# A change to a kernel

A Trainium2 kernel in raw Bass. Each change is traced through the code before it is run; then its result is given, and at the end why.

## The inputs

From the reference program:

~~~python
D_MODEL = 1024
BATCH = 1
SEQ = 512
DEPTH = 1
D_MIX = D_MODEL
HEAD_DIM = 64
ATTN_HEADS = (D_MIX // 2) // HEAD_DIM
ATTN_DIM = ATTN_HEADS * HEAD_DIM
CONV_DIM = D_MIX - ATTN_DIM
CONV_K = 3
IDX_HEADS = 8
IDX_DIM = 64
IDX_SCALE = (IDX_DIM ** -0.5) * (IDX_HEADS ** -0.5)
TOPK_KEYS_MAX = 256
QUERY_BLOCK = 128
ROPE_THETA = 500000.0
ROPE_DIM = HEAD_DIM // 4
N_EXPERTS = 64
TOP_K_EXPERTS = 8
EXPERT_DIM = 256
SHARED_DIM = 256
ROUTED_SCALE = 2.5
DISPATCH_BLOCK = 128
EPS = 1e-6
IN_SPLITS = (CONV_DIM, CONV_DIM, CONV_DIM, ATTN_DIM, ATTN_DIM, ATTN_DIM,
             IDX_HEADS * IDX_DIM, IDX_DIM, IDX_HEADS)
IN_COLS = sum(IN_SPLITS)
DEPTH_2 = 2
CHUNK = 64
Q_BLOCK = 128
N_MIXERS = 2
N_A = (DEPTH_2 + 1) // 2
N_B = DEPTH_2 // 2
MLA_HEADS = 8
MLA_NOPE = 128
MLA_ROPE = 64
MLA_V = 128
MLA_Q_RANK = 384
MLA_KV_RANK = 256
MLA_IN = MLA_Q_RANK + MLA_KV_RANK + MLA_ROPE
ROPE_THETA_2 = 10000.0
DIFF_HEADS = 8
DIFF_HEAD_DIM = 64
DIFF_V = 2 * DIFF_HEAD_DIM
def setup_inputs(seed=0):
    out = dict(first_inputs(seed))
    for name, value in second_inputs(seed + 1).items():
        if name != "x":
            out[name + "_2"] = value
    return out
def setup_inputs(seed=0):
    import zlib
    import numpy as np
    out = dict(_drawn_inputs(seed))
    spreads = {}
    factors = {'q_norm_g': 8.0,
     'k_norm_g': 8.0,
     'kidx_norm_g': 5.12,
     'mla_g_q_2': 8.0,
     'mla_g_kv_2': 8.0,
     'diff_lam_k1_2': 2.908,
     'diff_lam_q2_2': 56.472,
     'diff_lam_k2_2': 200.0,
     'diff_g_sub_2': 70.75}
    for name, (base, spread) in spreads.items():
        noise = np.random.default_rng([zlib.crc32(name.encode()), seed]).standard_normal(out[name].shape)
        drawn = base * np.exp(spread * noise) if base else spread * noise
        out[name] = __import__('jax').numpy.asarray(drawn.astype(out[name].dtype))
    for name, factor in factors.items():
        out[name] = (out[name] * factor).astype(out[name].dtype)
    return out
~~~

## The kernel

This version passes the check below. Parts that the changes do not touch are left out, as marked.

~~~python
from contextlib import ExitStack
import numpy as np
import concourse.bass as bass
from concourse import mybir
ALU = mybir.AluOpType
ACT = mybir.ActivationFunctionType
AX_X = mybir.AxisListType.X
F32 = mybir.dt.float32
F32R = mybir.dt.float32r
I32 = mybir.dt.int32
P = 128
D = 1024
S = 512
DT = D // P
NB = S // P
# ... lines 16 to 24 left out
CW = 1024
RING = 4
# ... lines 27 to 47 left out
def tiles_of(ms, ks, per_chunk):
    flat = [(u, k, k == 0, k == ks - 1) for u in range(ms) for k in range(ks)]
    out = []
    if ks > per_chunk:
        for u in range(ms):
            for a in range(0, ks, per_chunk):
                out.append([(u, k, k - a, k == 0, k == ks - 1) for k in range(a, min(a + per_chunk, ks))])
        return out
    whole = per_chunk // ks * ks
    for a in range(0, len(flat), whole):
        out.append([(u, k, t, f, l) for t, (u, k, f, l) in enumerate(flat[a:a + whole])])
    return out
STREAM = [("in1", 14), ("cv0", 2), ("v1", 4), ("cv1", 10), ("wout1", 8), ("shared", 6), ("experts", 6 * E),
          ("mla_in", 6), ("uk", 2), ("uv0", 1), ("uq", 6), ("uv1", 1),
          ("mla_out", 8), ("up0", 44), ("down0", 24),
          ("dv", 8), ("diff_in", 16), ("diff_out", 8), ("up1", 44), ("down1", 24)]
CHUNK_AT, _at = {}, 0
for _n, _c in STREAM:
    CHUNK_AT[_n] = _at
    _at += _c
CHUNKS = -(-(_at + AHEAD) // RING) * RING
EXPERT0 = CHUNK_AT["experts"]
# ... lines 70 to 78 left out
def build(nc, wstream, wada, cvec, consts, cols, rbias, positions, wexp, wrouter, lists, xT, out, first=True, second=True):
    with ExitStack() as ctx:
        sems = {}
        def sem(name):
            if name not in sems:
                sems[name] = ctx.enter_context(nc.semaphore(name))
            return sems[name]
        counted = {}
        def tally(name, n):
            before = counted.get(name, 0)
            counted[name] = before + n
            return sem(name), before
# ... lines 91 to 93 left out
        wh = sb("wh", [P, RING, CW], F32R)
        wl = sb("wl", [P, RING, CW], F32R)
# ... lines 96 to 111 left out
        def place(name, shape, at, dt=F32):
            n = int(np.prod(shape[1:]))
            assert at + n <= ARENA, (name, at, n)
            return nc.alloc_sbuf_tensor_at(name, shape, dt, offset=ARENA_AT + 4 * at)
        ARENA_AT = nc.sbuf_base - 4 * ARENA
        PS = ctx.enter_context(nc.psum_tensor("PS", [P, 8, 512], F32))
# ... lines 118 to 130 left out
        split_high, split_done, chunk_used = sem("split_high"), sem("split_done"), sem("chunk_used")
        bank_free = [sem("bank_free0"), sem("bank_free1")]
        bank_free += bank_free
# ... lines 134 to 136 left out
        def landed(ci):
            if EXPERT0 <= ci < EXPERT1:
                j = ci - EXPERT0
                return eraw[:, ER_PLACE[j % ER], :], expert_arrived[j % ER // 2], j // ER + 1, ER
            r = ci if ci < EXPERT0 else ci - 6 * E
            return raw[:, r % RING, :], raw_arrived[r % RING], r // RING + 1, RING
        def expert_pair(j, ci):
            return (eraw[:, ER_PLACE[j]:ER_PLACE[j] + 2, :].rearrange("p c n -> p (c n)"),
                    wstream[bass.ds(ci, 2)].rearrange("c p n -> (c p n)").rearrange("(p n) -> p n", p=P))
        def split_act(act, ci, more=0):
            src, arrived, turn, ring = landed(ci)
            act.wait_ge(arrived, 16 * turn + more * 16 // ring)
            act.wait_ge(chunk_used, ci + 1 + more)
            nc.scalar.activation(wh[:, ci % RING, :], src, ACT.Copy).then_inc(split_high, 1)
        def split_dve(dve, ci, more=0):
            src = landed(ci)[0]
            dve.wait_ge(split_high, ci + 1 + more)
            nc.vector.tensor_tensor(wl[:, ci % RING, :], src, wh[:, ci % RING, :].bitcast(F32),
                                    ALU.subtract).then_inc(split_done, 1)
# ... lines 156 to 178 left out
        def _(sp):
# ... lines 180 to 194 left out
            if first:
# ... lines 196 to 198 left out
                for c in range(RING, 36):
                    sp.wait_ge(split_done, c + 1 - RING)
                    sp.dma_start(raw[:, c % RING, :], wstream[c]).then_inc(raw_arrived[c % RING], 16)
                    for n in range(4, 16):
                        if ADA_HOOK[n - 4] + 5 == c:
                            sp.wait_ge(ada_used, 12 + n - 3)
                            sp.dma_start(ada_w[:, n % 4, :], wada[16 + n]).then_inc(ada_in[n % 4], 16)
                    for n in ADA_AFTER.get(c, ()):
                        sp.wait_ge(ada_used, 12 + n)
                        if n == 16:
                            sp.wait_ge(sem("att_masked"), 17)
                        sp.dma_start(ada_l[:], wada[16 + n]).then_inc(ada_in[n % 4], 16)
        @stage("pool")
        def _(pool):
            pool.sem_inc(chunk_used, RING)
            pool.sem_inc(sem("more_used"), ER)
            pool.sem_inc(sem("more_xt"), 1)
            pool.sem_inc(sem("more_y"), 1)
            pool.sem_inc(sem("more_sent"), 2)
            pool.sem_inc(bank_free[0], 1)
            pool.sem_inc(bank_free[1], 1)
        @stage("act")
        def _(act):
            act.dma_start(TMI[:], positions).then_inc(sem("pos_in"), 16)
            act.dma_start(C[:], cols).then_inc(sem("consts_in"), 16)
            act.dma_start(csilb[:], cvec).then_inc(sem("c_in"), 16)
            act.wait_ge(sem("consts_in"), 32)
            nc.scalar.activation(csil[:], C[:, COL_AT["c"][0]:COL_AT["c"][0] + DT], ACT.Silu).then_inc(sem("csil"), 1)
            act.wait_ge(sem("c_in"), 16)
            nc.scalar.activation(csilb[:], csilb[:], ACT.Silu).then_inc(sem("csil"), 1)
        def first_splits():
            @stage("act")
            def _(act):
                for c in range(AHEAD):
                    split_act(act, c)
            @stage("dve")
            def _(dve):
                for c in range(AHEAD):
                    split_dve(dve, c)
        unit_at = [0]
        inner_at = [0]
        finished = {}
        passed_act, passed_pool = sem("passed_act"), sem("passed_pool")
        passed_pe = passed_dve = passed_sp = sem("passed")
        def three_pass(o, lh, ll, rh, rl, start, stop):
            nc.tensor.matmul(o, lh, rh, start=start, stop=False)
            nc.tensor.matmul(o, lh, rl, start=False, stop=False)
            return nc.tensor.matmul(o, ll, rh, start=False, stop=stop)
# ... lines 247 to 255 stand in the diff
            n = len(pattern)
            inner = [t[0] for tiles in pattern for t in tiles[:-1] if t[4]]
            for x, u in enumerate(inner):
                finished[u0 + u] = (unit_done, inner_at[0] + x + 1, len(inner))
            for c, tiles in enumerate(pattern):
                if tiles[-1][4]:
                    finished[u0 + tiles[-1][0]] = (chunk_used, c0 + c + 1 + RING, n)
            inner_at[0] += len(inner) * loops
            assert units % 2 == 0 or loops == 1
            assert loops == 1 or n % RING == 0
            last_of = {}
            for c, tiles in enumerate(pattern):
                for t in tiles:
                    if t[4]:
                        last_of.setdefault(c, []).append(t[0])
            def bank(u):
                return (u0 + u) % 2
            def read_bank(u, i):
                return bank(u) + 2 * (four and isinstance(i, int) and u in (2, 3))
            def looped(eng, body):
                if loops == 1:
                    body(0)
                elif four:
                    body(0)
                    with eng.Fori(1, loops) as i:
                        body(i)
                else:
                    with eng.Fori(0, loops) as i:
                        body(i)
            @stage("pe")
            def _(pe):
                if ready:
                    pe.wait_ge(*ready)
                def body(i):
                    for c, tiles in enumerate(pattern):
                        if k_ready and c < (4 if four else 2) and isinstance(i, int) and i == 0:
                            continue
                        ci = c0 + c
                        pe.wait_ge(split_done, i * n + (ci + 1))
                        for w, (u, k, t, f, l) in enumerate(tiles):
                            if late_pe and c == n - 1 and w == len(tiles) - 1:
                                late_pe(pe)
                            if f:
                                spare = four and isinstance(i, int) and i * units + u in (4, 5)
                                pe.wait_ge(bank_free[bank(u)], i * (units // 2) + ((u0 + u) // 2 + 1) - spare)
                            if rhs_u:
                                rh, rl = rhs_u(pe, u, k, i)
                            else:
                                rh, rl = rhs(k)
                            r = slice(t * P, t * P + P)
                            mm = three_pass(PS[:, bank(u), :], wh[:, ci % RING, r], wl[:, ci % RING, r], rh, rl, f, l)
                            if l and w < len(tiles) - 1:
                                mm.then_inc(unit_done, 1)
                        mm.then_inc(chunk_used, 1)
                        if extra_pe:
                            extra_pe(pe, c)
                def first_pair():
                    for c in range(2):
                        pe.wait_ge(split_done, c0 + c + 1)
                        pe.wait_ge(bank_free[bank(c)], (u0 + c) // 2 + 1)
                    for t in range(len(pattern[0])):
                        k_ready(pe, t)
                        rh, rl = rhs(t)
                        r = slice(t * P, t * P + P)
                        for c in range(2):
                            ci = c0 + c
                            mm = three_pass(PS[:, bank(c), :], wh[:, ci % RING, r], wl[:, ci % RING, r], rh, rl,
                                            t == 0, t == len(pattern[0]) - 1)
                            if t == len(pattern[0]) - 1:
                                mm.then_inc(chunk_used, 1)
                    if extra_pe:
# ... lines 327 to 346 stand in the diff
                if k_ready:
                    if four:
                        first_four()
                    else:
                        first_pair()
                    body(0)
                    if four and loops > 1:
                        body(1)
                    if loops > 1:
                        with pe.Fori(2 if four else 1, loops) as i:
                            body(i)
                else:
                    looped(pe, body)
            @stage("act")
            def _(act):
                for w in before:
                    if w[0] == "act":
                        act.wait_ge(*w[1:])
                def body(i):
                    for c in range(n):
                        if c >= already or not isinstance(i, int):
                            split_act(act, c0 + c + AHEAD, i * n)
                        if extra_act:
                            extra_act(act, c)
                        for u in last_of.get(c, ()):
                            evac_act(act, u, i, read_bank(u, i), u0 + u)
                looped(act, body)
            @stage("dve")
            def _(dve):
                for w in before:
                    if w[0] == "dve":
                        dve.wait_ge(*w[1:])
                def body(i):
                    for c in range(n):
                        if first_dve:
                            first_dve(dve, c)
                        if c >= already or not isinstance(i, int):
                            split_dve(dve, c0 + c + AHEAD, i * n)
                        if extra_dve:
                            extra_dve(dve, c, i)
                        for u in last_of.get(c, ()):
                            evac_dve(dve, u, i, read_bank(u, i), u0 + u)
                looped(dve, body)
            return u0
# ... lines 391 to 400 left out
        def layer_norm(per, eps, gain, bias, high=None, low=None, whole_before=None):
# ... lines 402 to 406 left out
            u0 = unit_at[0]
# ... lines 408 to 410 left out
            def evacuated(eng, u):
                eng.wait_ge(bank_free[(u0 + u) % 2], (u0 + u) // 2 + 2)
            def square(act, m):
# ... lines 414 to 419 left out
                elif m >= 2:
# ... lines 421 to 486 left out
            def evac_dve(dve, u, i, b_, g):
# ... lines 488 to 492 left out
                nc.vector.tensor_tensor(x(7), x(7), PS[:, b_, :], ALU.add).then_inc(bank_free[b_], 1)
# ... lines 494 to 562 left out
            hooks = dict(extra_pe=pe_hook, late_pe=pe_late, extra_act=act_hook, extra_dve=dve_hook)
            return hooks, (residual(8, scale=ALPHA)[0], evac_dve), finish
# ... lines 565 to 567 left out
        def attention(name, heads, maps, dv, score, values, oh, ol, mask, scale, E_, Pt, S2,
# ... lines 569 to 575 left out
            (s_ready, sr0), (masked, mk0) = tally("att_scores", M * n), tally("att_masked", M * n)
# ... lines 577 to 589 left out
            def _(pe):
# ... lines 591 to 625 left out
                for s in range(n + 3):
# ... lines 627 to 630 left out
                    elif s < n and s % 2 == 0:
# ... lines 632 to 720 left out
        def token_major(name, chunks, xh, xl, dst, extra_dve=None, extra_act=None, extra_pe=None, free=None, banks=(2, 3, 4, 5), ready=(),
                        k_ready=None, already=0):
            c0 = CHUNK_AT[name] if isinstance(name, str) else name[1]
            evac, e0 = tally("rows_read", NB)
            @stage("pe")
            def _(pe):
                for w in ready:
                    pe.wait_ge(*w)
                for c in range(chunks):
                    ci = c0 + c
                    pe.wait_ge(split_done, ci + 1)
                    for kk in range(2):
                        k = 2 * c + kk
                        if k_ready:
                            k_ready(pe, k)
                        for tb in range(NB):
                            r = slice(tb * P, tb * P + P)
                            w = slice(kk * 512, kk * 512 + 512)
                            mm = three_pass(PS[:, banks[tb], :], xh(k)[:, r], xl(k)[:, r],
                                            wh[:, ci % RING, w], wl[:, ci % RING, w], k == 0, k == 2 * chunks - 1)
                    mm.then_inc(chunk_used, 1)
# ... lines 742 to 744 left out
            def _(act):
                for c in range(chunks):
                    if c >= already:
                        split_act(act, c0 + c + AHEAD)
                    if extra_act:
                        extra_act(act, c)
                act.wait_ge(chunk_used, c0 + chunks + RING)
                if free:
                    act.wait_ge(*free)
                for tb in range(NB):
                    nc.scalar.activation(dst(tb), PS[:, banks[tb], :], ACT.Copy).then_inc(evac, 1)
            @stage("dve")
            def _(dve):
                for c in range(chunks):
                    if c >= already:
                        split_dve(dve, c0 + c + AHEAD)
                    if extra_dve:
                        extra_dve(dve, c)
            return (evac, e0 + NB)
        def plain(dst_of, units):
            def a(act, u, i, b, g):
                pass
            def d(dve, u, i, b, g):
                unit_wait(dve, g, i, units)
                nc.vector.tensor_scalar(dst_of(u, i), PS[:, b, :], 1.0, None, ALU.mult).then_inc(bank_free[b], 1)
            return a, d
        def residual(units, scale=None, gate=None):
            def a(act, u, i, b, g):
                pass
            def d(dve, u, i, b, g):
                unit_wait(dve, g, i, units)
                x = X[:, i * units + u, :]
                if gate is not None:
                    nc.vector.scalar_tensor_tensor(out=x, in0=PS[:, b, :], scalar=gate(u), in1=x,
                                                   op0=ALU.mult, op1=ALU.add).then_inc(bank_free[b], 1)
                else:
                    nc.vector.scalar_tensor_tensor(out=x, in0=x, scalar=scale, in1=PS[:, b, :],
                                                   op0=ALU.mult, op1=ALU.add).then_inc(bank_free[b], 1)
            return a, d
        def gated(name, loops, sg, a_, ah, al, pairs, units, gate=None, down=None, g0=None, between=None):
# ... lines 785 to 793 left out
            def a(act, u, i, b, g):
# ... lines 795 to 798 left out
                if v % 2 == 0:
# ... lines 800 to 804 left out
                    act.sem_inc(bank_free[b], 1)
# ... lines 806 to 809 left out
            def d(dve, u, i, b, g):
# ... lines 811 to 816 left out
                nc.vector.tensor_tensor(a_[:, n % 2, :], sg[:, n % 2, :], PS[:, b, :], ALU.mult).then_inc(bank_free[b], 1)
# ... lines 818 to 828 left out
        if first:
# ... lines 830 to 992 left out
            def in1_evac(act, u, i, b, g):
                unit_wait(act, g, i, 14)
                if u == 0 or u >= 6:
# ... lines 996 to 1000 left out
                    nc.scalar.activation(source(u), PS[:, b, :], ACT.Identity, bias=const("zero"),
                                         scale=gain).then_inc(bank_free[b], 1)
                else:
                    nc.scalar.activation(source(u), PS[:, b, :], ACT.Copy).then_inc(bank_free[b], 1)
# ... lines 1005 to 1174 left out
            linear("in1", tiles_of(14, 8, 8), 1, 14, ht, in1_evac, nothing, extra_pe=front_pe, extra_act=front_act,
                   extra_dve=lambda dve, c, i: front_dve(dve, c), k_ready=lambda pe, k: pe.wait_ge(norm_out, no0 + k + 1))
            conv_x, conv_u, conv_full, conv_high, conv_low = (sem("conv_" + x) for x in ("x", "u", "full", "high", "low"))
            def conv_load(act, t, b):
                if t:
                    act.wait_ge(conv_u, t)
                nc.scalar.activation(U[:], PS[:, b, :], ACT.Copy).then_inc(bank_free[b], 1)
                act.drain().then_inc(conv_x, 1)
            def conv_gate(dve, t, b):
                dve.wait_ge(conv_x, t + 1)
                nc.vector.tensor_tensor(U[:], PS[:, b, :], U[:], ALU.mult).then_inc(bank_free[b], 1)
# ... lines 1186 to 1196 left out
            def conv_out(dve, t, b):
                if t:
                    dve.wait_ge(conv_high, t)
                nc.vector.tensor_tensor(CVT[:], PS[:, b, :], GT[:], ALU.mult).then_inc(bank_free[b], 1)
# ... lines 1201 to 1210 left out
            linear("cv0", tiles_of(2, 8, 8), 1, 2, ht, cv0_act, cv0_dve, extra_pe=lambda pe, c: front_pe(pe, 14 + c),
# ... lines 1212 to 1216 left out
            cv1 = CHUNK_AT["cv1"]
            cu0 = unit_at[0]
            unit_at[0] += 10
            def cv_bank(f):
                return (cu0 + f) % 2
            def fill_pe(pe, s):
# ... lines 1223 to 1225 left out
                ci = cv1 + f
                if part == 0:
                    pe.wait_ge(split_done, ci + 1)
                    pe.wait_ge(bank_free[cv_bank(f)], (cu0 + f) // 2 + 1)
                for k in (range(0, 3), range(3, 6), range(6, 8))[part]:
                    r = slice(k * P, k * P + P)
                    mm = three_pass(PS[:, cv_bank(f), :], wh[:, ci % RING, r], wl[:, ci % RING, r], *ht(k), k == 0, k == 7)
                if part == 2:
                    mm.then_inc(chunk_used, 1)
            def fill_act(act, s):
# ... lines 1236 to 1238 left out
                if part == 0 and 1 <= f <= 10 and (f - 1) % 3 == 1:
                    act.wait_ge(chunk_used, cv1 + f + RING)
# ... lines 1241 to 1245 left out
            def fill_dve(dve, s):
# ... lines 1247 to 1253 left out
                if part == 0 and 1 <= f <= 10 and (f - 1) % 3 == 2:
                    dve.wait_ge(chunk_used, cv1 + f + RING)
# ... lines 1256 to 1258 left out
                if part == 0 and 1 <= f <= 10 and (f - 1) % 3 == 0:
                    dve.wait_ge(chunk_used, cv1 + f + RING)
# ... lines 1261 to 1292 left out
            def _(sp):
# ... lines 1294 to 1300 left out
                with sp.Fori(9, EXPERT0 // RING) as i:
                    for c in range(RING):
                        sp.wait_ge(split_done, i * RING + (c + 1 - RING))
# ... lines 1304 to 1308 left out
            def wout_ready(pe, k):
                if k < 4:
                    pe.wait_ge(conv_low, k + 1)
                elif k == 4:
# ... lines 1313 to 1317 left out
            wu0 = unit_at[0]
            def x2_square(act, m):
                act.wait_ge(bank_free[(wu0 + m) % 2], (wu0 + m) // 2 + 2)
# ... lines 1321 to 1338 left out
            linear("wout1", tiles_of(8, 8, 8), 1, 8,
                   lambda k: (CVh[:, k, :], CVl[:, k, :]) if k < 4 else (Oh[:, k - 4, :], Ol[:, k - 4, :]),
                   *residual(8, gate=lambda u: cond[:, 16 + u:17 + u]), k_ready=wout_ready,
# ... lines 1342 to 1368 left out
            def _(sp):
                for j in range(0, 4, 2):
                    sp.dma_start(*expert_pair(j, EXPERT0 + j)).then_inc(expert_arrived[j // 2], 16)
                sp.wait_ge(chunk_used, CHUNK_AT["shared"] + RING)
# ... lines 1373 to 1386 left out
                for c in range(RING):
                    sp.wait_ge(split_done, EXPERT0 + c + 1 - RING)
# ... lines 1389 to 1395 left out
            def _(act):
# ... lines 1397 to 1416 left out
                split_act(act, CHUNK_AT["shared"] + AHEAD)
# ... lines 1418 to 1475 left out
            lower, upper = slice(0, HALF), slice(HALF, P)
# ... lines 1477 to 1513 left out
            def _(dve):
# ... lines 1515 to 1555 left out
                split_dve(dve, CHUNK_AT["shared"] + AHEAD)
# ... lines 1557 to 1631 left out
            for c in range(2):
                order = ((0, 0), (1, 0), (0, 1), (1, 1), (2, 0), (2, 1), (3, 0), (3, 1)) if c == 0 else \
                    [(m, k) for m in range(4) for k in range(2)]
                one.append([(4 + 4 * c + m, 8 + k, 2 * m + k, k == 0, k == 1) for m, k in order])
            ga, gd, hid, hid0 = gated("shared", 1, SGs, AFs, lambda n, i: AHh[:, n, :], lambda n, i: AHl[:, n, :], 2, 12,
                                      down=1, between=lambda dve, n: list_rounds(dve, 9 + 2 * n, 10 + 2 * n))
            def shared_out(dve, u, i, b, g):
                unit_wait(dve, g, i, 12)
                nc.vector.scalar_tensor_tensor(out=Xm(u - 4), in0=PS[:, b, :], scalar=cond[:, 36 + u:37 + u],
                                               in1=Xm(u - 4), op0=ALU.mult, op1=ALU.add).then_inc(bank_free[b], 1)
# ... lines 1642 to 1686 left out
            unit_s = unit_at[0]
# ... lines 1688 to 1691 left out
            linear("shared", one, 1, 12, ht, ga, shared_dve, rhs_u=shared_rhs, k_ready=shared_ready,
                   extra_dve=shared_hook, first_dve=shared_first, already=1)
# ... lines 1694 to 1703 left out
            def _(sp):
                sp.wait_ge(sem("xg_in0"), 16)
                for j in range(8, ER, 2):
                    if j == 10:
                        sp.wait_ge(chunk_used, EXPERT0 + RING)
                    sp.dma_start(*expert_pair(j, EXPERT0 + j)).then_inc(expert_arrived[j // 2], 16)
                with sp.Fori(1, 6 * E // ER) as i:
                    for j in range(0, ER, 2):
                        sp.wait_ge(split_done, i * ER + (EXPERT0 + j + 2 - ER))
                        sp.dma_start(*expert_pair(j, i * ER + (EXPERT0 + j))).then_inc(expert_arrived[j // 2], 16)
            cb = CHUNK_AT["experts"]
            unit_x = unit_at[0]
            assert unit_x % 2 == 0
# ... lines 1717 to 1739 left out
            def pe_up(pe, n, i, c):
                s = n % 2
                ci = up_chunk(n, c)
# ... lines 1743 to 1746 left out
                pe.wait_ge(split_done, i * 24 + ci + 1)
                for kk in range(2):
                    k = 2 * c + kk
                    r, w = slice(k * P, k * P + P), slice(kk * 512, kk * 512 + 512)
                    mm = three_pass(PS[:, s, :], XTh[:, s, r], XTl[:, s, r], wh[:, ci % RING, w], wl[:, ci % RING, w],
                                    k == 0, k == 7)
                mm.then_inc(chunk_used, 1)
# ... lines 1754 to 1761 left out
            def pe_down(pe, n, i, c):
                s = n % 2
                ci = down_chunk(n, c)
# ... lines 1765 to 1768 left out
                pe.wait_ge(split_done, i * 24 + ci + 1)
                r = slice(c * P, c * P + P)
                for half in range(2):
                    w = slice(half * 512, half * 512 + 512)
                    mm = three_pass(PS[:, 6 + half, :], HHh[:, s, r], HHl[:, s, r], wh[:, ci % RING, w], wl[:, ci % RING, w],
                                    c == 0, c == 1)
                mm.then_inc(chunk_used, 1)
            def act_xt(act, n, i):
                s = n % 2
                act.wait_ge(xt_ps, i * 4 + n + 1)
                if n >= 2:
                    act.wait_ge(chunk_used, i * 24 + up_end(n - 2))
# ... lines 1781 to 1786 left out
            def act_silu(act, n, i):
                s = n % 2
                act.wait_ge(chunk_used, i * 24 + up_end(n))
# ... lines 1790 to 1805 left out
            def act_y(act, n, i):
                s = n % 2
                act.wait_ge(chunk_used, i * 24 + down_end(n))
# ... lines 1809 to 1833 left out
            def scatter(pool, n, i):
# ... lines 1835 to 1838 left out
                elif n == 0:
# ... lines 1840 to 1875 left out
            def more_xh(act, p, i=0):
                act.wait_ge(ov["xt"], i * GROUP + (p + 2))
                if isinstance(i, int) and p == 0:
                    act.wait_ge(chunk_used, up_end(E - 2))
# ... lines 1880 to 1884 left out
            def more_high(act, p, c, i=0):
# ... lines 1886 to 1888 left out
                act.wait_ge(chunk_used, EXPERT1 + RING if g > 2 else EXPERT1 + g + 1)
                nc.scalar.activation(wh[:, g % RING, :], eraw[:, ER_PLACE[g % ER], :], ACT.Copy).then_inc(ov["high"], 1)
            def more_low(dve, p, c, i=0):
                g = 6 * p + c
                dve.wait_ge(ov["high"], i * (6 * GROUP) + (g + 1))
                nc.vector.tensor_tensor(wl[:, g % RING, :], eraw[:, ER_PLACE[g % ER], :],
                                        wh[:, g % RING, :].bitcast(F32), ALU.subtract).then_inc(ov["split"], 1)
# ... lines 1896 to 1907 left out
            def _(pe):
                def prologue():
                    pe.wait_ge(bank_free[0], unit_x // 2 + 1)
                    for c in range(4):
                        if c == 2:
                            pe_xt(pe, 1, 0)
                            pe.wait_ge(bank_free[1], unit_x // 2 + 1)
                        pe_up(pe, 0, 0, c)
                def step(n, i):
# ... lines 1917 to 1923 left out
                    elif n + 2 == E:
# ... lines 1925 to 1936 left out
            def _(act):
                def split(ci, at):
                    if ci < EXPERT1:
                        split_act(act, ci, at)
# ... lines 1941 to 1947 left out
                def step(n, i):
                    at = i * 24
                    if n + 1 < E:
                        c0 = up_chunk(n + 1, 0)
                        split(c0 + 0 + AHEAD, at)
                    act_ht(act, n, i)
                    if n + 1 < E:
                        split(c0 + 1 + AHEAD, at)
# ... lines 1956 to 1959 left out
                        split(c0 + 2 + AHEAD, at)
                        split(c0 + 3 + AHEAD, at)
# ... lines 1962 to 1973 left out
            def _(dve):
                def split(ci, at):
                    if ci < EXPERT1:
                        split_dve(dve, ci, at)
# ... lines 1978 to 1984 left out
                def step(n, i):
                    at = i * 24
                    if n + 1 < E:
                        c0 = up_chunk(n + 1, 0)
                        split(c0 + 0 + AHEAD, at)
# ... lines 1990 to 1992 left out
                    if n + 1 < E:
                        split(c0 + 1 + AHEAD, at)
# ... lines 1995 to 1998 left out
                        split(c0 + 2 + AHEAD, at)
                        split(c0 + 3 + AHEAD, at)
# ... lines 2001 to 2019 left out
            def _(pool):
# ... lines 2021 to 2028 left out
                def step(n, i):
# ... lines 2030 to 2039 left out
                    elif n + 2 < E:
# ... lines 2041 to 2061 left out
            def _(sp):
                sp.wait_ge(sem("blocks_dma"), 32)
                more[sp.engine] = more_count(sp)
                def block_(p, i):
                    e = sp.value_load(TB[0:1, bass.ds(i * (3 * GROUP) + 3 * p, 1)] if not isinstance(i, int)
                                      else TB[0:1, 3 * p:3 * p + 1], min_val=0, max_val=E - 1)
                    sp.wait_ge(split_done, EXPERT1 - (p + 1) % 2 * 6)
# ... lines 2069 to 2081 left out
                with sp.Fori(EXPERT0 // RING + 1, CHUNKS // RING - 6 * E // RING) as i:
                    for c in range(RING):
                        sp.wait_ge(split_done, i * RING + (6 * E + c + 1 - RING))
# ... lines 2085 to 2126 left out
            def _(pe):
                def block_(p, i):
                    pe.wait_ge(ov["xl"], i * GROUP + (p + 1))
                    for c in range(6):
# ... lines 2131 to 2142 left out
                        for kk in range(2):
                            w = slice(kk * 512, kk * 512 + 512)
                            wgh, wgl = wh[:, g % RING, w], wl[:, g % RING, w]
                            if c < 4:
                                r = slice((2 * c + kk) * P, (2 * c + kk) * P + P)
                                mm = three_pass(PS[:, 0, :], XTh[:, 0, r], XTl[:, 0, r], wgh, wgl,
                                                c + kk == 0, c + kk == 4)
                            else:
                                r = slice((c - 4) * P, (c - 3) * P)
                                mm = three_pass(PS[:, 6 + kk, :], HHh[:, 0, r], HHl[:, 0, r], wgh, wgl, c == 4, c == 5)
# ... lines 2153 to 2245 left out
        if second:
# ... lines 2247 to 2268 left out
            lu0 = unit_at[0]
            def lat_evacuated(eng, u):
                eng.wait_ge(bank_free[(lu0 + u) % 2], (lu0 + u) // 2 + 2)
# ... lines 2272 to 2301 left out
            def rope_turn(pe, t):
                if t == 0:
                    lat_evacuated(pe, 2)
                else:
                    pe.wait_ge(bank_free[(qu0 + t - 1) % 2], (qu0 + t - 1) // 2 + 2)
# ... lines 2307 to 2352 left out
            linear("mla_in", tiles_of(6, 8, 8), 1, 6, ht, *plain(lambda u, i: LAT[:, u, :], 6),
                   k_ready=lat_ready, extra_pe=lat_pe, extra_act=lat_act,
# ... lines 2355 to 2364 left out
            linear("uk", tiles_of(8, 2, 8), 1, 8, lambda k: (LATh[:, k, :], LATl[:, k, :]),
# ... lines 2366 to 2377 left out
            qu0 = unit_at[0]
            uq = tiles_of(12, 3, 8)
# ... lines 2380 to 2392 left out
            linear("uq", uq, 1, 12, lambda k: (LATh[:, 2 + k, :], LATl[:, 2 + k, :]),
# ... lines 2394 to 2406 left out
            def a2_ready(pe):
                pe.wait_ge(*vm_in)
                pe.wait_ge(rope_out, ro2 + 5)
                pe.wait_ge(bank_free[0], unit_at2 // 2 + 1)
                pe.wait_ge(bank_free[1], unit_at2 // 2 + 1)
            unit_at2 = unit_at[0]
            assert unit_at2 % 2 == 0
# ... lines 2414 to 2422 left out
            hooks, evac, mix_finish = mix_norm(0)
            linear("mla_out", tiles_of(8, 8, 8), 1, 8, ht, *evac, ready=heads2, **hooks)
# ... lines 2425 to 2429 left out
            def ffn(i_, mix_finish):
                mixn, mix_whole = mix_finish(whole_now=False, fourth=CHUNK_AT[f"up{i_}"] + AHEAD)
# ... lines 2432 to 2436 left out
                linear(f"up{i_}", tiles_of(4, 8, 8), 11, 4, ht, ga, gd, k_ready=tile_by_tile(mixn), four=True, already=1)
# ... lines 2438 to 2441 left out
                hooks, evac, finish = layer_norm(3, "eps5", lambda m: col("ffn_g", 8 * i_ + m),
                                                 lambda m: col("ffn_b", 8 * i_ + m), *((None, None) if i_ else (Hh, Hl)),
                                                 whole_before=mix_whole)
                linear(f"down{i_}", tiles_of(8, FT, 8), 1, 8, None, *evac, rhs_u=hidden, **hooks)
                return finish(whole_pool=not i_, fourth=None if i_ else CHUNK_AT["dv"] + AHEAD)
            ffn0, ffn0_whole = ffn(0, mix_finish)
            QD = place("QD", [P, 4, S], 0)
            OHh = place("OHh", [P, 8, S], 2048, F32R)
            OHl = place("OHl", [P, 8, S], 6144, F32R)
            VD = place("VD", [P, NB, 2, 512], 10240)
            S2d = place("S2d", [P, 2, 2, S], 14336)
            Ed = place("Ed", [P, 3, 2, S], 16384)
            Ptd = place("Ptd", [P, 2, S], 19456)
            OD = place("OD", [P, 3, S], 20480)
            ALH = place("ALH", [P, 2, S], 22016)
            alibi_in, al0 = tally("att_alibi", 8)
            al_used = counted["att_masked"]
            def slope_act(act, s_):
                h = 0 if s_ == 0 else s_ // 4 + 1
                if (s_ == 0 or s_ % 4 == 1) and h < 8:
                    for g in (0, 1) if s_ == 0 else (h,) if h > 1 else ():
                        if g >= 2:
                            act.wait_ge(sem("att_masked"), al_used + 2 * 4 * (g - 1))
                        nc.scalar.activation(ALH[:, g % 2, :], const("alibi"), ACT.Copy,
                                             scale=-(2.0 ** (-float(g + 1))) * HD ** 0.5).then_inc(alibi_in, 1)
            def slope(dve, h, j, w, m):
                if j == 0 and m == 0:
                    dve.wait_ge(alibi_in, al0 + h + 1)
                return ALH[:, h % 2, S - w:S]
            du = unit_at[0] // 2 + 1
            vd0_in = token_major(("dv0", CHUNK_AT["dv"]), 4, Hh, Hl, lambda tb: VD[:, tb, 0, :], banks=(0, 1, 6, 7),
                                 ready=[(bank_free[0], du), (bank_free[1], du)], k_ready=tile_by_tile(ffn0), already=1)
            vd_in = token_major(("dv1", CHUNK_AT["dv"] + 4), 4, Hh, Hl, lambda tb: VD[:, tb, 1, :])
            dq = CHUNK_AT["diff_in"]
            qk0 = unit_at[0]
            unit_at[0] += 16
            QK_AHEAD = 20
            def qk_bank(f):
                return (qk0 + f) % 2
            def qk_tile(f):
                return QD[:, f // 2 % 2 * 2 + f % 2, :]
            def qk_products(pe, first_, last_):
                for t in range(first_, min(last_, 128)):
                    f, k = t // 8, t % 8
                    if k == 0:
                        pe.wait_ge(split_done, dq + f + 1)
                        pe.wait_ge(bank_free[qk_bank(f)], (qk0 + f) // 2 + 1)
                    r = slice(k * P, k * P + P)
                    mm = three_pass(PS[:, qk_bank(f), :], wh[:, (dq + f) % RING, r], wl[:, (dq + f) % RING, r], *ht(k),
                                    k == 0, k == 7)
                    if k == 7:
                        mm.then_inc(chunk_used, 1)
            def qk_evacuate(dve, f):
# ... lines 2495 to 2502 stand in the diff
            def qk_act(act, s_):
                if s_ % 2 == 0 and 3 <= s_ // 2 + 2 <= 15:
                    split_act(act, dq + s_ // 2 + 2 + AHEAD)
            def qk_dve(dve, s_):
                if s_ % 2 == 0 and 3 <= s_ // 2 + 2 <= 15:
                    split_dve(dve, dq + s_ // 2 + 2 + AHEAD)
                if s_ % 2 == 1 and 2 <= (s_ + 3) // 2 <= 15:
                    qk_evacuate(dve, (s_ + 3) // 2)
            @stage("pe")
            def _(pe):
                pe.wait_ge(*vd0_in)
                qk_products(pe, 0, QK_AHEAD)
            @stage("act")
            def _(act):
                for f in range(3):
                    split_act(act, dq + f + AHEAD)
            @stage("dve")
            def _(dve):
                for f in range(2):
                    split_dve(dve, dq + f + AHEAD)
                    qk_evacuate(dve, f)
                split_dve(dve, dq + 2 + AHEAD)
            (od_sq, os0), (od_sum, om0), (od_root, or0) = (tally("norm_squares", 8), tally("norm_squares_used", 8),
                                                          tally("norm_root", 8))
            (od_z, oz0), (od_h, oh0), (od_l, ol0) = (tally("norm_" + x, 8) for x in ("scaled", "high", "out"))
            def head_at(s_, first_):
                h = (s_ - first_) // 4
                return h if s_ >= first_ and (s_ - first_) % 4 == 0 and h < 8 else None
            def root_pe(pe, s_):
                h = head_at(s_, 9)
                if h is not None and h < 7:
                    pe.wait_ge(od_root, or0 + h + 1)
            def sum_pe(pe, s_):
                h = head_at(s_, 8)
                if h is not None:
                    pe.wait_ge(od_sq, os0 + h + 1)
                    pe.wait_ge(sem("att_turned_copied"), turned0 + min(s_ - 2, 32))
                    nc.tensor.matmul(PS[:, 4 + (s_ + 1) % 2, :], const("ones"), sq[:, h % 2, :], start=True,
                                     stop=True).then_inc(od_sum, 1)
            def head_act(act, s_):
                slope_act(act, s_)
                qk_act(act, s_)
                h = head_at(s_, 3)
                if h is not None and h >= 3:
                    act.wait_ge(od_l, ol0 + h - 2)
                h = head_at(s_, 7)
                if h is not None:
                    if h >= 2:
                        act.wait_ge(od_sum, om0 + h - 1)
                    act.wait_ge(sem("att_out_read"), read0 + 4 * h + 4)
                    nc.scalar.activation(sq[:, h % 2, :], OD[:, h % 3, :], ACT.Square, scale=P ** -0.5).then_inc(od_sq, 1)
                h = head_at(s_, 10)
                if h is not None:
                    act.wait_ge(od_z, oz0 + h + 1)
                    nc.scalar.activation(OHh[:, h, :], OD[:, h % 3, :], ACT.Copy).then_inc(od_h, 1)
            def root_act(act, s_):
                h = head_at(s_, 8)
                if h is not None:
                    act.wait_ge(od_sum, om0 + h + 1)
                    if h:
                        act.wait_ge(od_z, oz0 + h)
                    nc.scalar.activation(rstd[:], PS[:, 4 + (s_ + 1) % 2, :], ACT.Ln, bias=const("eps6"))
                    act.drain()
                    nc.scalar.activation(rstd[:], rstd[:], ACT.Exp, scale=-0.5).then_inc(od_root, 1)
            def head_dve(dve, s_):
                qk_dve(dve, s_)
                h = head_at(s_, 9)
                if h is not None:
                    dve.wait_ge(od_root, or0 + h + 1)
                    nc.vector.scalar_tensor_tensor(out=OD[:, h % 3, :], in0=OD[:, h % 3, :], scalar=lamc[:, 5:6], in1=rstd[:],
                                                   op0=ALU.mult, op1=ALU.mult).then_inc(od_z, 1)
                h = head_at(s_, 11)
                if h is not None:
                    dve.wait_ge(od_h, oh0 + h + 1)
                    nc.vector.tensor_tensor(OHl[:, h, :], OD[:, h % 3, :], OHh[:, h, :].bitcast(F32),
                                            ALU.subtract).then_inc(od_l, 1)
            turned0, read0 = counted["att_turned_copied"], counted["att_out_read"]
            def a3_ready(pe):
                pe.wait_ge(*vd_in)
            attention("a3", 8, 2, P,
                      lambda h, m: [(QD[m * HD:m * HD + HD, h % 2 * 2, :], QD[m * HD:m * HD + HD, h % 2 * 2 + 1, :])],
                      lambda h, kb: VD[:, kb, h // 4, (h % 4) * P:(h % 4) * P + P],
# ... lines 2585 to 2592 stand in the diff
                for s_ in range(35, 39):
                    head_act(act, s_)
                    root_act(act, s_)
            @stage("dve")
            def _(dve):
                for s_ in range(36, 40):
                    head_dve(dve, s_)
# ... lines 2600 to 2607 stand in the diff
            for m in range(DT):
                sp.wait_ge(last_whole[0], last_whole[1] - DT + m + 1)
                sp.dma_start(out[:, m, :], X[:, m, :]).then_inc(sem("stored"), 16)
            sp.wait_ge(sem("stored"), 16 * DT)
        block = ctx.enter_context(nc.Block())
        @block.tensor
        def _(pe):
            for f in programs["pe"]:
                f(pe)
        @block.scalar
        def _(act):
            for f in programs["act"]:
                f(act)
        @block.vector
        def _(dve):
            for f in programs["dve"]:
                f(dve)
        @block.gpsimd
        def _(pool):
            for f in programs["pool"]:
                f(pool)
        @block.sync
        def _(sp):
            for f in programs["sp"]:
                f(sp)
def stationary_chunks(w, per_chunk=8):
    k, m = w.shape[0] // P, w.shape[1] // P
    t = w.reshape(k, P, m, P).transpose(2, 0, 1, 3)
    out = []
    for chunk in tiles_of(m, k, per_chunk):
        c = np.zeros((P, CW), w.dtype)
        for u, kk, at, _, _ in chunk:
            c[:, at * P:(at + 1) * P] = t[u, kk]
        out.append(c)
    return out
def moving_chunks(w):
    k = w.shape[0] // P
    t = w.reshape(k, P, 512)
    return [np.concatenate([t[a], t[a + 1]], 1) for a in range(0, k, 2)]
def expert_chunks(w1, w3, w2):
    g, u = stationary_chunks(w1), stationary_chunks(w3)
    return [g[0], u[0], g[1], u[1]] + stationary_chunks(w2)
def routed_chunks(a):
    up = np.concatenate([a["w1"][0], a["w3"][0]], 2).reshape(E, 4, 2, P, 512)
    return up.transpose(0, 1, 3, 2, 4).reshape(E, 4, P, CW), a["w2"][0].reshape(E, 2, P, CW)
# ... lines 2653 to 2710 left out
def stream(a):
# ... lines 2712 to 2751 left out
    assert len(out) == _at, (len(out), _at)
# ... lines 2753 to 2809 left out
~~~

## The check

Each version is built for the chip and then run in the instruction-level simulator with its race detector on. The run must end, and the outputs must be finite and agree with the reference within bounds. A version can fail by a data race, a semaphore race, a deadlock, NaN or inf, wrong values, a read of memory that it has not written, or a refusal by the build. The simulator fills memory that was never written with NaN and refuses most reads of bytes that still belong to an earlier tile.

## Change 1, to the kernel above

~~~diff
--- before.py
+++ after.py
@@ -247,9 +247,26 @@
         FOUR_ORDER = ([(t, c) for t in (0, 1) for c in range(3)] + [(t, 3) for t in (0, 1)]
                       + [(t, c) for t in range(2, DT - 2) for c in range(4)]
                       + [(t, c) for c in range(4) for t in (DT - 2, DT - 1)])
+        def four_products(pe, c0, u0, rhs, k_ready, order, spare_free=None):
+            for t, c in order:
+                b = (u0 + c) % 2 + c // 2 * 2
+                if c == 0:
+                    k_ready(pe, t)
+                if t == 0:
+                    pe.wait_ge(split_done, c0 + c + 1)
+                    if c < 2:
+                        pe.wait_ge(bank_free[b], (u0 + c) // 2 + 1)
+                    elif spare_free:
+                        pe.wait_ge(*spare_free)
+                rh, rl = rhs(t)
+                r = slice(t * P, t * P + P)
+                ci = c0 + c
+                mm = three_pass(PS[:, b, :], wh[:, ci % RING, r], wl[:, ci % RING, r], rh, rl, t == 0, t == DT - 1)
+                if t == DT - 1:
+                    mm.then_inc(chunk_used, 1)
         def linear(name, pattern, loops, units, rhs, evac_act, evac_dve, act_incs=None, before=(), extra_dve=None,
                    ready=None, chunk0=None, rhs_u=None, extra_pe=None, extra_act=None, k_ready=None, late_pe=None,
-                   already=0, first_dve=None, four=False):
+                   already=0, first_dve=None, four=False, four_order=FOUR_ORDER, spare_free=None):
             c0 = CHUNK_AT[name] if chunk0 is None else chunk0
             u0 = unit_at[0]
             unit_at[0] += units * loops
@@ -327,20 +344,7 @@
                         extra_pe(pe, 0)
                         extra_pe(pe, 1)
                 def first_four():
-                    for t, c in FOUR_ORDER:
-                        if c == 0:
-                            k_ready(pe, t)
-                        if t == 0:
-                            pe.wait_ge(split_done, c0 + c + 1)
-                            if c < 2:
-                                pe.wait_ge(bank_free[bank(c)], (u0 + c) // 2 + 1)
-                        rh, rl = rhs(t)
-                        r = slice(t * P, t * P + P)
-                        ci = c0 + c
-                        mm = three_pass(PS[:, read_bank(c, 0), :], wh[:, ci % RING, r], wl[:, ci % RING, r], rh, rl,
-                                        t == 0, t == DT - 1)
-                        if t == DT - 1:
-                            mm.then_inc(chunk_used, 1)
+                    four_products(pe, c0, u0, rhs, k_ready, four_order, spare_free)
                     if extra_pe:
                         for c in range(4):
                             extra_pe(pe, c)
@@ -2495,8 +2499,18 @@
                 dve.wait_ge(chunk_used, dq + f + 1 + RING)
                 nc.vector.tensor_scalar(qk_tile(f), PS[:, qk_bank(f), :], 1.0, None,
                                         ALU.mult).then_inc(bank_free[qk_bank(f)], 1)
+            do0, do_unit = CHUNK_AT["diff_out"], unit_at[0]
+            OUT_AT = {28 + k: [(k, 0), (k, 1)] for k in range(6)}
+            OUT_BEHIND = [(k, c) for k in range(5) for c in (2, 3)]
+            OUT_LAST = [(5, 2), (5, 3)] + [(6, c) for c in range(4)] + [(7, c) for c in range(4)]
+            def out_rhs(k):
+                return OHh[:, k, :], OHl[:, k, :]
+            def out_pe(pe, order):
+                four_products(pe, do0, do_unit, out_rhs, heads_ready, order, (sem("att_masked"), counted["att_masked"]))
             def qk_pe(pe, s_):
                 qk_products(pe, QK_AHEAD + 4 * s_, QK_AHEAD + 4 * s_ + 4)
+                if s_ in OUT_AT:
+                    out_pe(pe, OUT_AT[s_])
                 if s_ % 4 == 0 and s_ < 32:
                     for f in (s_ // 2, s_ // 2 + 1):
                         pe.wait_ge(bank_free[qk_bank(f)], (qk0 + f) // 2 + 2)
@@ -2585,8 +2599,10 @@
                       lambda h, j: OD[:, h % 3, j * P:(j + 1) * P], None,
                       slope, HD ** -0.5, Ed, Ptd, S2d, depth=1, base=2, ready_pe=a3_ready, fill_pe=qk_pe, fill_act=head_act,
                       fill_dve=head_dve, turn_pe=root_pe, late_pe=sum_pe, late_act=root_act)
+            masked3 = counted["att_masked"]
             @stage("pe")
             def _(pe):
+                out_pe(pe, OUT_BEHIND)
                 sum_pe(pe, 36)
             @stage("act")
             def _(act):
@@ -2600,8 +2616,9 @@
             def heads_ready(pe, k):
                 pe.wait_ge(od_l, ol0 + k + 1)
             hooks, evac, mix_finish = mix_norm(1)
-            linear("diff_out", tiles_of(8, 8, 8), 1, 8, lambda k: (OHh[:, k, :], OHl[:, k, :]), *evac, before=[("dve",) + ffn0_whole], k_ready=heads_ready,
-                   **hooks)
+            assert unit_at[0] == do_unit
+            linear("diff_out", tiles_of(8, 8, 8), 1, 8, out_rhs, *evac, before=[("dve",) + ffn0_whole], k_ready=heads_ready,
+                   four=True, four_order=OUT_LAST, spare_free=(sem("att_masked"), masked3), **hooks)
             last_out, last_whole = ffn(1, mix_finish)
         @stage("sp")
         def _(sp):
~~~

### Trace

1. Hunks in order.
 - `four_products` is new: matmuls into bank `b = (u0 + c) % 2 + c // 2 * 2` (0 to 3), reading `wh`/`wl` slots, waiting on `split_done`, `bank_free` and `spare_free`, and incrementing `chunk_used` at t = 7.
 - `linear` gains `four_order` and `spare_free`.
 - `first_four` now calls `four_products`.
 - `do0`, `do_unit`, `OUT_AT`, `OUT_BEHIND`, `OUT_LAST`, `out_rhs` and `out_pe` are new; `qk_pe` calls `out_pe` at steps 28 to 33.
 - The PE stage after attention runs `out_pe(pe, OUT_BEHIND)` before `sum_pe(pe, 36)`.
 - `diff_out` becomes `four=True` with `OUT_LAST`.

2. Is the shared function equal to the old `first_four`? Old bank: `read_bank(c, 0)` = `(u0 + c) % 2`, plus 2 for c in (2, 3). The new formula gives the same. The `split_done` and `bank_free` waits are carried over, and `spare_free=None` adds none. The other `four` user, `up{i_}`, keeps `FOUR_ORDER`. Equal.

3. Names. `heads_ready` and `masked3` are bound in the same function. Stage bodies run from `programs[...]` inside the block at the end, so the late definition of `heads_ready` is in time. `counted["att_masked"]` inside `out_pe` is then read at its final value; a3 is the last printed attention, so it equals `masked3`.

4. Order coverage. `OUT_AT` gives k 0 to 5 for c 0, 1. `OUT_BEHIND` gives k 0 to 4 for c 2, 3. `OUT_LAST` gives (5,2), (5,3), then k 6 and 7 for all four. That is 12 + 10 + 10 = 32 products, each once. Each c has start at t = 0 and stop at t = 7. The chunk increments still come in order c = 0 to 3, in the t = 7 group. Complete.

5. Banks 0 and 1 at step 28. `qk_products` ends when `20 + 4*s + 4` reaches 128, so at s = 26. At s = 28 the first product waits `bank_free >= (do_unit + c)//2 + 1`, with `do_unit = qk0 + 16`. That is qk0//2 + 9 for even qk0, which takes all eight evacuations of that bank, ending with f = 14 or 15. `qk_evacuate(15)` runs at DVE step 27. No later qk write goes there. Closed by that wait.

6. Operands at those steps. At s = 28 + k, `heads_ready` wants `od_l >= ol0 + k + 1`. `head_dve` writes OHl for head k at s_ = 11 + 4k: head 0 at 11, head 4 at 27, head 5 at 31, against the PE steps 28, 32, 33. OHl's increment follows `od_h`, which follows the OHh write. Both operands are ordered, and the PE trails DVE's step.

7. Weights for c 0, 1. `split_done >= do0 + 1` and `do0 + 2`. `qk_act`/`qk_dve` split `dq + s_//2 + 2 + AHEAD` up to index 15, at s_ = 26, giving chunk `dq + 15 + AHEAD = do0 + AHEAD - 1`. With AHEAD at least 2, chunks do0 and do0 + 1 are there.

8. Weights for c 2, 3 in `OUT_BEHIND`. The second entry (0, 3) executes `pe.wait_ge(split_done, c0 + c + 1)` = do0 + 4. Which chunks have been split? Through do0 + AHEAD - 1 only. The AHEAD assignment itself is in omitted lines, but printed lines bear on it. The chunk called `fourth` is `CHUNK_AT[...] + AHEAD`, so index 3. `FOUR_ORDER` runs `for c in range(3)` over two tiles before touching chunk 3. `fourth` is split in the norm's finish ahead of the `up` stage, and a value of 4 there would need `chunk_used >= ci + 1`, meaning that stage's own first chunk already consumed. These agree on AHEAD = 3.

9. So with AHEAD = 3 the last chunk split during attention is do0 + 2, giving `split_done` = do0 + 3. Who splits do0 + 3? `diff_out` passes no `already`, so its act body at c = 0 does `split_act(act, c0 + c + AHEAD, ...)`, which is chunk do0 + 3, and its dve body pairs it. Could a step between do it? `head_act(35..38)` calls `qk_act`, whose guard `s_ // 2 + 2 <= 15` fails from s_ = 28 on. `mix_norm(1)` is given no chunk. Only the `linear` stage does it.

10. What precedes that split on ScalarE's queue? The act stage after attention: for s_ 35 to 38, `head_act` then `root_act`. At s_ = 36, `head_at(36, 8)` = 7, so `act.wait_ge(od_sum, om0 + 8)`. The eighth `od_sum` increment is `sum_pe(pe, 36)`, `head_at(36, 8)` = 7 again. On the PE program that call now stands after `out_pe(pe, OUT_BEHIND)`.

11. Closing the loop. PE: (0, 2) passes with `split_done >= do0 + 3`; (0, 3) waits for do0 + 4. ScalarE: `root_act(36)` waits for `od_sum` from a PE instruction behind that wait. `split_act(do0 + 3)` stands behind `root_act(36)`. DVE: `head_dve(37)` waits `od_root` from the same `root_act(36)`, and its split stands behind that too. Each engine executes its own stream in order; the Trainium skill states that an engine has its own instruction stream and meets others only through semaphores. Could the credit side release it? `split_act` for do0 + 3 would need `chunk_used >= do0 + 4`, met since dq + 15 was used, but the instruction is never reached. The cycle is complete.

12. Did the code before have it? There `sum_pe(pe, 36)` came straight after attention, with no `diff_out` product before it, so ScalarE could pass to its split. The cycle comes from the insertion.

13. Remaining places. Banks 2, 3 in `OUT_BEHIND` wait for all `att_masked` increments, which free the score tiles as far as printed lines show; attention's bank plan is left out. `sum_pe(36)` uses bank 4 + 37 % 2 = 5, apart from 0 to 3. `read_bank` in evacuation adds 2 for u 2, 3, matching the writes. The `spare` term lowers `bank_free` for units 4 and 5, as in the other four-wide use. No earlier fault found.

14. Forecast: banks, operands and order hold, but PE stops at `split_done >= do0 + 4` while ScalarE's split of that chunk sits behind the sum that PE has yet to issue. With AHEAD = 3 this is certain on every schedule; the only doubt is that its assignment is not printed.

Verdict before the run: it deadlocks (chance of passing: 8 in 100).

### Result

The version deadlocked.

~~~text
DeadlockException: Deadlock detected!
simulate(): machine quiescent with 7 timeline(s) still parked — deadlock:
  Core 0: PE waits for DVE, DVE waits for ACT, ACT waits for PE.
  The program has branches, so an instruction said to be still to come may never run.
  Core 0: PE is stuck at I-9571 (EventSemaphore, just before kernel.py:244): split_done (Sem105) is 547 and must be >= 548. DVE I-19331 (TensorTensor, kernel.py:154) would add 1, but comes 3 instructions after I-19326, where DVE is stuck; 39 more instructions would add to it.
  Core 0: DVE is stuck at I-19326 (TensorScalarPtr, kernel.py:2586): norm_root (Sem134) is 13 and must be >= 14. ACT I-14870 (Activation, kernel.py:2580) would add 1, but comes 3 instructions after I-14867, where ACT is stuck; 2 more instructions would add to it.
  Core 0: ACT is stuck at I-14867 (EventSemaphore, just before kernel.py:2578): norm_squares_used (Sem133) is 30 and must be >= 31. PE I-9601 (Matmult, kernel.py:2554) would add 1, but comes 29 instructions after I-9571, where PE is stuck; 2 more instructions would add to it.
  Core 0: PL is stuck at I-22610 (EventSemaphore, just after kernel.py:539): barrier_Pool_Activation_PE_DVE_SP_gather (Sem96) is 0 and must be >= 4. SP I-22607 (Drain, just after kernel.py:2627) would add 1, but comes 13 instructions after I-22769, where SP is stuck; 3 more instructions would add to it.
  ... the rest is left out
~~~

## Trying a fix

Steps 8 to 11 found it: PE's `split_done` 547 against 548 is chunk `do0 + 3`; ACT's `norm_squares_used` 30 against 31 is the sum behind `OUT_BEHIND`. A repair can split that chunk during attention, as `qk_act` and `qk_dve` do others, keeping `OUT_BEHIND` early.

~~~diff
--- before.py
+++ after.py
@@ -2516,8 +2516,8 @@
                         pe.wait_ge(bank_free[qk_bank(f)], (qk0 + f) // 2 + 2)
             def qk_act(act, s_):
-                if s_ % 2 == 0 and 3 <= s_ // 2 + 2 <= 15:
+                if s_ % 2 == 0 and 3 <= s_ // 2 + 2 <= 16:
                     split_act(act, dq + s_ // 2 + 2 + AHEAD)
             def qk_dve(dve, s_):
-                if s_ % 2 == 0 and 3 <= s_ // 2 + 2 <= 15:
+                if s_ % 2 == 0 and 3 <= s_ // 2 + 2 <= 16:
                     split_dve(dve, dq + s_ // 2 + 2 + AHEAD)
                 if s_ % 2 == 1 and 2 <= (s_ + 3) // 2 <= 15:
@@ -2619,5 +2619,5 @@
             assert unit_at[0] == do_unit
             linear("diff_out", tiles_of(8, 8, 8), 1, 8, out_rhs, *evac, before=[("dve",) + ffn0_whole], k_ready=heads_ready,
-                   four=True, four_order=OUT_LAST, spare_free=(sem("att_masked"), masked3), **hooks)
+                   four=True, four_order=OUT_LAST, spare_free=(sem("att_masked"), masked3), already=1, **hooks)
             last_out, last_whole = ffn(1, mix_finish)
         @stage("sp")
~~~

At step 28 both engines split `do0 + 3`; the slot's last reader, chunk `dq + 15`, is issued at PE step 26, which needs no later split. `already=1` removes the duplicate, so the counts stay in order and PE reaches `sum_pe(pe, 36)`. The remaining risk is hidden: the left-out norm hooks may use banks 2 or 3, or assume the two-chunk start of `diff_out`. The `four=True` start of `up` makes a clash less likely. Chance of passing: 85 in 100.

The patched version passed the check.

The pass confirms that the ring of waits is gone and that no second fault stood behind it in the simulator; the patched version was not run on a chip. The patch cures the fault: chunk `do0 + 3` is split once, during attention, and `OUT_BEHIND` keeps its early place, so no part of the change is given up. The forecast's worry about the norm hooks was a guess at left-out lines, and the check reported no fault there.

## Why change 1 failed

The rule comes from the code: each engine runs its own program in order, and PE may not use a chunk before `split_done` counts it. A PE wait placed ahead of a sum may therefore count only splits that ScalarE and DVE can reach without that sum. Before the change `sum_pe(pe, 36)` came first, and no `diff_out` product stood ahead of it. A chip would hang too (not run): the Trainium skill's "Debugging Trainium Hangs" lists unsatisfiable semaphore waits as a cause.

The trace in hindsight. The forecast was right. Steps 8 to 11 decided it: the `(0, 3)` wait for do0 + 4, the missing split of do0 + 3, and ScalarE held at `od_sum` for head 7. Summing `STREAM` up to `diff_out`, with `E` taken as `N_EXPERTS` = 64 (its assignment is left out), gives do0 = 544; the 547 splits made by then settle the doubt in step 8, which inferred AHEAD = 3. Step 13 leaned on attention's unprinted bank plan; the patched version passed with that plan unchanged.

To carry over. When matmuls are moved ahead of another PE instruction, check for each `split_done` value they wait on which ScalarE and DVE instruction raises it, and whether that split stands behind something only the delayed PE instruction releases.
